# A change to a kernel

A Trainium2 kernel in Tile. Each change is traced through the code before it is run; then its result is given, and at the end why.

## The inputs

From the reference program:

~~~python
D_MODEL = 1024
BATCH = 1
SEQ = 512
DEPTH = 2
N_META = 16
S5_GROUP = 16
S5_GROUPS = D_MODEL // S5_GROUP
S5_STATE = 64
N_HEADS = 16
HEAD_DIM = D_MODEL // N_HEADS
D_FF = ((8 * D_MODEL + 3 * 256 - 1) // (3 * 256)) * 256
Q_BLOCK = 128
N_A_LAYERS = DEPTH // 2
N_B_LAYERS = DEPTH - N_A_LAYERS
RMS_EPS = 1e-6
DT_MIN = 1e-3
DT_MAX = 1e-1
kernel_name = "s5_yoco_stickbreaking_hybrid"
_drawn_inputs = setup_inputs
def setup_inputs(seed: int = 0) -> dict:
    key = jax.random.key(seed)
    ks = jax.random.split(key, 24)
    f32 = jnp.float32
    G, P, C = S5_GROUPS, S5_STATE, S5_GROUP
    HD = N_HEADS * HEAD_DIM
    x = jax.random.normal(ks[0], (BATCH, SEQ, D_MODEL), f32)
    meta_tokens = jax.random.normal(ks[1], (N_META, D_MODEL), f32)
    norm_mix = 1.0 + 0.02 * jax.random.normal(ks[2], (DEPTH, D_MODEL), f32)
    norm_ffn = 1.0 + 0.02 * jax.random.normal(ks[3], (DEPTH, D_MODEL), f32)
    n_idx = jnp.arange(P, dtype=f32)
    s5_a_re = -0.5 + 0.01 * jax.random.normal(ks[4], (N_A_LAYERS, G, P), f32)
    s5_a_im = math.pi * n_idx + 0.01 * jax.random.normal(ks[5], (N_A_LAYERS, G, P), f32)
    s5_log_dt = jax.random.uniform(ks[6], (N_A_LAYERS, G), f32, math.log(DT_MIN), math.log(DT_MAX))
    s5_b_re = jax.random.normal(ks[7], (N_A_LAYERS, G, P, C), f32) * (2 * C) ** -0.5
    s5_b_im = jax.random.normal(ks[8], (N_A_LAYERS, G, P, C), f32) * (2 * C) ** -0.5
    s5_c_re = jax.random.normal(ks[9], (N_A_LAYERS, G, C, P), f32) * P ** -0.5
    s5_c_im = jax.random.normal(ks[10], (N_A_LAYERS, G, C, P), f32) * P ** -0.5
    s5_d = jax.random.normal(ks[11], (N_A_LAYERS, D_MODEL), f32)
    s5_w_glu = jax.random.normal(ks[12], (N_A_LAYERS, D_MODEL, 2 * D_MODEL), f32) * D_MODEL ** -0.5
    norm_kv = 1.0 + 0.02 * jax.random.normal(ks[13], (D_MODEL,), f32)
    w_kv = jax.random.normal(ks[14], (D_MODEL, 2 * HD), f32) * D_MODEL ** -0.5
    w_q = jax.random.normal(ks[15], (N_B_LAYERS, D_MODEL, HD), f32) * D_MODEL ** -0.5
    w_o = jax.random.normal(ks[16], (N_B_LAYERS, HD, D_MODEL), f32) * HD ** -0.5
    w_ffn_in = jax.random.normal(ks[17], (DEPTH, D_MODEL, 2 * D_FF), f32) * D_MODEL ** -0.5
    w_ffn_out = jax.random.normal(ks[18], (DEPTH, D_FF, D_MODEL), f32) * D_FF ** -0.5
    norm_final = 1.0 + 0.02 * jax.random.normal(ks[19], (D_MODEL,), f32)
    return {"x": x, "meta_tokens": meta_tokens, "norm_mix": norm_mix, "norm_ffn": norm_ffn,
            "s5_a_re": s5_a_re, "s5_a_im": s5_a_im, "s5_log_dt": s5_log_dt,
            "s5_b_re": s5_b_re, "s5_b_im": s5_b_im, "s5_c_re": s5_c_re, "s5_c_im": s5_c_im,
            "s5_d": s5_d, "s5_w_glu": s5_w_glu, "norm_kv": norm_kv, "w_kv": w_kv,
            "w_q": w_q, "w_o": w_o, "w_ffn_in": w_ffn_in, "w_ffn_out": w_ffn_out,
            "norm_final": norm_final}
def setup_inputs(seed=0):
    import zlib
    import numpy as np
    out = dict(_drawn_inputs(seed))
    spreads = {}
    factors = {'norm_mix': 5.137,
     'norm_ffn': 2.989,
     's5_a_re': 8.0,
     'norm_kv': 4.878,
     'norm_final': 2.846}
    for name, (base, spread) in spreads.items():
        noise = np.random.default_rng([zlib.crc32(name.encode()), seed]).standard_normal(out[name].shape)
        drawn = base * np.exp(spread * noise) if base else spread * noise
        out[name] = __import__('jax').numpy.asarray(drawn.astype(out[name].dtype))
    for name, factor in factors.items():
        out[name] = (out[name] * factor).astype(out[name].dtype)
    return out
~~~

## The kernel

This version passes the check below. Parts that the changes do not touch are left out, as marked.

~~~python
import math
from contextlib import ExitStack
import numpy as np
import concourse.bass as bass
import concourse.tile as tile
from concourse import mybir
from concourse._compat import with_exitstack
F32 = mybir.dt.float32
F32R = mybir.dt.float32r
BF16 = mybir.dt.bfloat16
I32 = mybir.dt.int32
ACTF = mybir.ActivationFunctionType
ALU = mybir.AluOpType
PSUM = bass.MemoryType.PSUM
DRAM = bass.MemoryType.DRAM
D = 1024
KD = D // 128
NTOK = 528
NREAL = 512
T = 8
NCH = NTOK // T
NG = 64
NPAIR = NG // 2
NST = 64
# ... lines 25 to 30 stand in the diff
EPS = 1e-6
MAGIC = 12582912.0
# ... lines 33 to 39 stand in the diff
    base = ctx.enter_context(tc.tile_pool(name="base", bufs=1))
    raw_p = ctx.enter_context(tc.tile_pool(name="wraw", bufs=3))
    wh_p = ctx.enter_context(tc.tile_pool(name="wh", bufs=3))
    wl_p = ctx.enter_context(tc.tile_pool(name="wl", bufs=3))
    rs_p = ctx.enter_context(tc.tile_pool(name="rs", bufs=1))
    x_p = ctx.enter_context(tc.tile_pool(name="xs", bufs=1))
    dram = ctx.enter_context(tc.tile_pool(name="dram", bufs=2, space=DRAM))
    h = [base.tile([128, NTOK], F32, tag=f"h{k}", name=f"h{k}") for k in range(KD)]
    gv = base.tile([128, 7, KD], F32, tag="gv", name="gv")
    ident = base.tile([128, 128], F32, tag="ident", name="ident")
    ones = base.tile([128, 128], F32, tag="ones", name="ones")
    epsc = base.tile([128, 1], F32, tag="epsc", name="epsc")
    steps = []
    def add_w(src, n, kt):
        for f in range(n):
            k0 = 0
            while k0 < kt:
# ... lines 57 to 63 stand in the diff
        steps.append((w_kv, hp, 0, KD))
        steps.append((w_q, hp, 0, KD))
        steps.append((w_kv, KD + hp, 0, KD))
    add_w(w_o, KD, KD)
    add_w(w_in1, 2 * KF, KD)
    add_w(w_out1, KD, KF)
    raws, splits = {}, {}
    state = {"load": 0, "split": 0, "use": 0}
    def w_load(n):
        while state["load"] <= min(n, len(steps) - 1):
            i = state["load"]
            src, f, k0, nk = steps[i]
            r = raw_p.tile([128, 8, 128], F32, tag="raw", name=f"raw{i}")
            sp.dma_start(out=r[:, 0:nk, :], in_=src[f, :, k0 * 128:(k0 + nk) * 128].rearrange("p (k m) -> p k m", m=128))
            raws[i] = r
            state["load"] += 1
    def w_split(n):
        while state["split"] <= min(n, len(steps) - 1):
            i = state["split"]
            w_load(i + 2)
            src, f, k0, nk = steps[i]
            r = raws.pop(i)[:, 0:nk, :]
            wh = wh_p.tile([128, 8, 128], F32R, tag="wh", name=f"wh{i}")
            wl = wl_p.tile([128, 8, 128], F32R, tag="wl", name=f"wl{i}")
            act.activation(out=wh[:, 0:nk, :], in_=r, func=ACTF.Copy)
            dve.tensor_tensor(out=wl[:, 0:nk, :], in0=r, in1=wh[:, 0:nk, :], op=ALU.subtract)
            splits[i] = (wh, wl)
            state["split"] += 1
    def w_next():
# ... lines 93 to 95 left out
        return splits.pop(i), steps[i][3], steps[i][2]
    def mm_steps(ps, xh, xl, cols, first=True, last=True):
        (wh, wl), nk, k0 = w_next()
        for k in range(nk):
            kk = k0 + k
            for j, (w, x) in enumerate(((wh, xh), (wh, xl), (wl, xh))):
                for (pc, c0, n) in cols:
                    pe.matmul(ps[pc][:, 0:n], lhsT=w[:, k, :], rhs=x[kk][:, c0:c0 + n],
                              start=(first and k == 0 and j == 0), stop=(last and k == nk - 1 and j == 2))
            yield
    def mm_tile(ps, xh, xl, cols, first=True, last=True):
        for _ in mm_steps([ps[:, 0], ps[:, 1]], xh, xl, cols, first, last):
            pass
    COLS_A = [(0, 0, 264), (1, 264, 264)]
    def x_tiles(tag, n):
        a = [x_p.tile([128, n], F32R, tag=f"{tag}h{k}", name=f"{tag}h{k}") for k in range(KD)]
        b = [x_p.tile([128, n], F32R, tag=f"{tag}l{k}", name=f"{tag}l{k}") for k in range(KD)]
        return a, b
    def split_x(k, xh, xl, n, gain):
        if gain is None:
            act.activation(out=xh[k], in_=h[k][:, 0:n], func=ACTF.Copy)
            dve.tensor_tensor(out=xl[k], in0=h[k][:, 0:n], in1=xh[k], op=ALU.subtract)
        else:
            g = gv[:, gain, k:k + 1]
            act.activation(out=xh[k], in_=h[k][:, 0:n], func=ACTF.Copy, scale=g)
            dve.scalar_tensor_tensor(out=xl[k], in0=h[k][:, 0:n], scalar=g, in1=xh[k], op0=ALU.mult, op1=ALU.subtract)
    def ssq_add(k, ssq, n, eng=None):
        e = eng or pool
        if k == 0:
            e.tensor_tensor(out=ssq, in0=h[k][:, 0:n], in1=h[k][:, 0:n], op=ALU.mult)
        else:
            sq = rs_p.tile([128, NTOK], F32, tag="sq", name="sq")
            e.tensor_tensor(out=sq[:, 0:n], in0=h[k][:, 0:n], in1=h[k][:, 0:n], op=ALU.mult)
            e.tensor_tensor(out=ssq, in0=ssq, in1=sq[:, 0:n], op=ALU.add)
# ... lines 130 to 141 stand in the diff
        v, t = tmp
        for j in range(2):
            pe.matmul(ps[j][:, 0:m], lhsT=ones, rhs=ssq[:, j * m:(j + 1) * m], start=True, stop=True)
        for j in range(2):
            dve.tensor_scalar(out=v[:, j * m:(j + 1) * m], in0=ps[j][:, 0:m], scalar1=1.0 / D, scalar2=EPS, op0=ALU.mult, op1=ALU.add)
        rn, v, t = r[:, 0:n], v[:, 0:n], t[:, 0:n]
        act.preload_act_table_set("natural_log_exp_and_others")
        act.activation(out=t, in_=v, func=ACTF.Ln)
        act.activation(out=rn, in_=t, func=ACTF.Exp, scale=-0.5)
        dve.tensor_tensor(out=t, in0=rn, in1=rn, op=ALU.mult)
        dve.tensor_tensor(out=t, in0=t, in1=v, op=ALU.mult)
        dve.tensor_scalar(out=t, in0=t, scalar1=-0.5, scalar2=1.5, op0=ALU.mult, op1=ALU.add)
        dve.tensor_tensor(out=rn, in0=rn, in1=t, op=ALU.mult)
        return r
    sp.dma_start(out=gv, in_=gvec)
    dve.memset(ones, 1.0)
# ... lines 158 to 173 stand in the diff
        rev = s5.tile([NCH, NCH], F32, tag="rev", name="rev")
        with tc.tile_pool(name="init", bufs=1) as ini:
            def sm(tag, shape=(128, NPAIR), dt=F32):
# ... lines 177 to 196 stand in the diff
                n = sm(f"{tg}n")
                p = sm(f"{tg}p")
                dve.tensor_scalar(out=x, in0=x, scalar1=-87.0, scalar2=88.0, op0=ALU.max, op1=ALU.min)
                dve.tensor_scalar(out=t, in0=x, scalar1=1.4426950408889634, scalar2=MAGIC + 127.0, op0=ALU.mult, op1=ALU.add)
                dve.tensor_scalar(out=n, in0=t, scalar1=MAGIC + 127.0, scalar2=None, op0=ALU.subtract)
                dve.scalar_tensor_tensor(out=x, in0=n, scalar=-0.693359375, in1=x, op0=ALU.mult, op1=ALU.add)
                dve.scalar_tensor_tensor(out=x, in0=n, scalar=2.12194440e-4, in1=x, op0=ALU.mult, op1=ALU.add)
                dve.tensor_scalar(out=t.bitcast(I32), in0=t.bitcast(I32), scalar1=23, scalar2=None, op0=ALU.logical_shift_left)
                dve.tensor_scalar(out=p, in0=x, scalar1=1.0 / 5040, scalar2=None, op0=ALU.mult)
                for c in (1.0 / 720, 1.0 / 120, 1.0 / 24, 1.0 / 6, 0.5, 1.0):
                    dve.scalar_tensor_tensor(out=p, in0=p, scalar=c, in1=x, op0=ALU.add, op1=ALU.mult)
                dve.scalar_tensor_tensor(out=dst, in0=p, scalar=1.0, in1=t, op0=ALU.add, op1=ALU.mult)
            dt = sm("dt")
            ang = sm("ang")
            kq = sm("kq")
            ph = sm("ph", (128, T + 1, NPAIR), I32)
            phc = sm("phc", (128, NCH, NPAIR), I32)
            pha = sm("pha", (128, NCH, NPAIR))
            hpi = sm("hpi", (128, 1))
            mg = sm("mg", (128, T + 1, NPAIR))
            xa = sm("xa")
            pool.memset(ph[:, 0, :], 0)
            pool.memset(phc[:, 0, :], 0)
            dve.memset(hpi, math.pi / 2)
# ... lines 221 to 226 stand in the diff
                dve.scalar_tensor_tensor(out=ang, in0=kq, scalar=c, in1=ang, op0=ALU.mult, op1=ALU.add)
            dve.tensor_scalar(out=ang, in0=ang, scalar1=4294967296.0 / (2 * math.pi), scalar2=2147483520.0, op0=ALU.mult, op1=ALU.min)
            dve.tensor_scalar(out=ph[:, 1, :], in0=ang, scalar1=-2147483520.0, scalar2=None, op0=ALU.max)
            def int_powers(p, cnt):
                n = 2
                while n < cnt:
                    m = min(n, cnt - n)
                    pool.tensor_tensor(out=p[:, n, :], in0=p[:, n // 2, :], in1=p[:, n // 2, :], op=ALU.add)
                    if m > 1:
                        pool.tensor_tensor(out=p[:, n + 1:n + m, :], in0=p[:, 1:m, :],
                                           in1=p[:, n:n + 1, :].to_broadcast([128, m - 1, NPAIR]), op=ALU.add)
                    n += m
# ... lines 239 to 245 stand in the diff
                m = n // 2
# ... lines 247 to 265 stand in the diff
            fi = sm("fi")
            am1 = sm("am1")
            dve.tensor_tensor(out=den, in0=are, in1=are, op=ALU.mult)
            dve.tensor_tensor(out=t0, in0=aim, in1=aim, op=ALU.mult)
            dve.tensor_tensor(out=den, in0=den, in1=t0, op=ALU.add)
            dve.reciprocal(out=den, in_=den)
            dve.tensor_scalar(out=am1, in0=pr[:, 0, 1, :], scalar1=1.0, scalar2=None, op0=ALU.subtract)
            a_i = pr[:, 1, 1, :]
            dve.tensor_tensor(out=fr, in0=am1, in1=are, op=ALU.mult)
            dve.tensor_tensor(out=t0, in0=a_i, in1=aim, op=ALU.mult)
            dve.tensor_tensor(out=fr, in0=fr, in1=t0, op=ALU.add)
            dve.tensor_tensor(out=fr, in0=fr, in1=den, op=ALU.mult)
            dve.tensor_tensor(out=fi, in0=a_i, in1=are, op=ALU.mult)
# ... lines 279 to 346 stand in the diff
            m = mtile[o % 2]
# ... lines 348 to 385 stand in the diff
            dve.tensor_tensor(out=t1, in0=v, in1=cb, op=ALU.mult)
            dve.tensor_tensor(out=t2, in0=v, in1=sb, op=ALU.mult)
            dve.tensor_tensor(out=t1[:, 0], in0=t1[:, 0], in1=t2[:, 1], op=ALU.add)
# ... lines 389 to 417 stand in the diff
            for b in range(2):
                act.activation(out=zf.rearrange("p a s -> p s a")[:, 4 * b:4 * b + 4], in_=zp[:, b, 0:4 * NCH].rearrange("p (s a) -> p s a", s=4), func=ACTF.Gelu_apprx_tanh)
# ... lines 420 to 438 stand in the diff
        m = n // 2
        with ExitStack() as fx:
            hp_ = fx.enter_context(tc.tile_pool(name="hid", bufs=1))
            ft = fx.enter_context(tc.tile_pool(name="ft", bufs=2))
            psum = fx.enter_context(tc.tile_pool(name="psF", bufs=4, space=PSUM))
            def bank2(name):
                return psum.tile([128, 2, 512], F32, tag="b2", name=name)
# ... lines 446 to 448 left out
            for f in range(KF):
                if len(cols) == 2:
                    pg, pu = bank2("pg"), bank2("pu")
                    mm_tile(pg, xh, xl, cols)
                    mm_tile(pu, xh, xl, cols)
                    ga, ua = pg[:, :, 0:m], pu[:, :, 0:m]
                    shp = lambda t: t.rearrange("p (a b) -> p a b", a=2)
                else:
                    pgu = bank2("pgu")
# ... lines 458 to 461 left out
                if rstd is None:
                    rp = bank2("rp")
                    rstd = make_rstd([rp[:, 0], rp[:, 1]], ssq, n, [ft.tile([128, n], F32, tag=x, name=x) for x in ("g", "s")])
                rv = shp(rstd[:, 0:n])
                g_ = ft.tile([128, n], F32, tag="g", name="g")
                s_ = ft.tile([128, n], F32, tag="s", name="s")
                dve.tensor_tensor(out=shp(g_), in0=ga, in1=rv, op=ALU.mult)
                act.activation(out=s_, in_=g_, func=ACTF.Silu)
                pool.tensor_tensor(out=s_, in0=s_, in1=rstd[:, 0:n], op=ALU.mult)
                dve.tensor_tensor(out=shp(s_), in0=shp(s_), in1=ua, op=ALU.mult)
                act.activation(out=hh[f], in_=s_, func=ACTF.Copy)
                dve.tensor_tensor(out=hl[f], in0=s_, in1=hh[f], op=ALU.subtract)
            for d in range(KD):
                ps = bank2("po")
                c = cols
                mm_tile(ps, hh, hl, c, True, False)
                mm_tile(ps, hh, hl, c, False, False)
                mm_tile(ps, hh, hl, c, False, True)
                if len(cols) == 2:
                    hv = h[d][:, 0:n].rearrange("p (a b) -> p a b", a=2)
                    dve.tensor_tensor(out=hv, in0=hv, in1=ps[:, :, 0:m], op=ALU.add)
# ... lines 483 to 494 left out
    with ExitStack() as ax:
        ac = ax.enter_context(tc.tile_pool(name="ac", bufs=1))
        qk = ax.enter_context(tc.tile_pool(name="qk", bufs=2))
        pz = ax.enter_context(tc.tile_pool(name="pz", bufs=2, space=PSUM))
        pw = ax.enter_context(tc.tile_pool(name="pw", bufs=2, space=PSUM))
        pj = ax.enter_context(tc.tile_pool(name="pj", bufs=3, space=PSUM))
        pp = ax.enter_context(tc.tile_pool(name="pp", bufs=1, space=PSUM))
# ... lines 502 to 506 left out
        sp.dma_start(out=mtmp[:, 0:128], in_=c_mask)
# ... lines 508 to 511 left out
        of = [ac.tile([128, NREAL], F32, tag=f"of{k}", name=f"of{k}") for k in range(KD)]
# ... lines 513 to 517 left out
        def proj_k(hp):
            ps = [bank(pj, "pj"), bank(pj, "pj")]
            yield from mm_steps(ps, kvh, kvl, COLS_A)
            if not rb:
                rp = [bank(pz, "z"), bank(pz, "z")]
                rb.append(make_rstd(rp, ssq2, NTOK, [ac.tile([128, NTOK], F32, tag=x, name=x) for x in ("kf", "ob")]))
# ... lines 524 to 532 left out
        def proj_q(hp):
            ps = bank(pj, "pj")
# ... lines 535 to 546 left out
        def proj_v(hp):
            ps = [bank(pj, "pj"), bank(pj, "pj")]
# ... lines 549 to 556 left out
            s0 = vp0.rearrange("p (k e x) -> p k e x", k=4, e=2)
            s1 = vp1[0:16, 0:128].rearrange("p (e x) -> p e x", e=2)
# ... lines 559 to 623 left out
        def att_pv(hd):
            hp, hh_ = divmod(hd, 2)
            ps = bank(pp, "pv")
# ... lines 627 to 653 left out
        def o_steps(d):
            ps = bank(pj, "pj")
            yield from mm_steps([ps], oh, ol, [(0, 0, NREAL)])
            opend.append((d, ps))
        def all_steps():
            for hp in range(KD):
# ... lines 660 to 666 left out
                yield from proj_v(hp)
        steps_it = all_steps()
        for w in range(2 * KD + 3):
            ev = micro(w)
            for s_ in range(12):
                next(steps_it, None)
                for e in ev.get(s_, []):
                    e()
            if w == 2 * KD:
                for k in range(6):
                    osplit(k)
        for k in range(6, KD):
            osplit(k)
        for d in range(KD):
            for _ in o_steps(d):
                pass
            _, ps = opend.pop()
            dve.tensor_tensor(out=h[d][:, 0:NREAL], in0=h[d][:, 0:NREAL], in1=ps, op=ALU.add)
            ssq_add(d, ssq3, NREAL)
    x2h, x2l = x_tiles("x", NREAL)
    for d in range(KD):
# ... lines 688 to 690 left out
    with tc.tile_pool(name="fin", bufs=3) as fin, tc.tile_pool(name="psE", bufs=1, space=PSUM) as psE:
        rp = psE.tile([128, 2, 512], F32, tag="rp", name="rp")
        r = make_rstd([rp[:, 0], rp[:, 1]], ssq4, NREAL, [fin.tile([128, NREAL], F32, tag="o", name="o") for _ in range(2)])
        for d in range(KD):
            t = fin.tile([128, NREAL], F32, tag="o", name="o")
            dve.scalar_tensor_tensor(out=t, in0=h[d][:, 0:NREAL], scalar=gv[:, G_FIN, d:d + 1], in1=r[:, 0:NREAL], op0=ALU.mult, op1=ALU.mult)
            sp.dma_start(out=out[d], in_=t)
def _build(tc, *args):
    with tc.manual_schedule():
        trunk_kernel(tc, *args)
def _pack(i):
    f = np.float32
    a = {k: np.asarray(v) for k, v in i.items()}
    tok = np.concatenate([a["meta_tokens"], a["x"][0]], 0)
    c = np.ascontiguousarray
    o = {}
    o["xt"] = c(tok.reshape(NCH, T, D)[:, ::-1])
    o["xu"] = c(tok.reshape(NCH, T, NG, CH)[:, ::-1].transpose(1, 3, 2, 0).reshape(128, NG, NCH))
    o["xn"] = c(tok[::-1].T.reshape(KD, 128, NTOK).transpose(1, 0, 2))
    def gp(m):
        m = m.reshape((NPAIR, 2, NST) + m.shape[2:])
# ... lines 712 to 721 stand in the diff
    o["c_rev"] = c(np.eye(NCH, dtype=f)[::-1])
    o["c_i16"] = c(np.tile(np.eye(CH, dtype=f), (8, 1)))
    q, k = np.meshgrid(np.arange(128), np.arange(128), indexing="ij")
    o["c_mask"] = np.where(k <= q, f(-1e30), f(0)).astype(f)
    def pw(w, order=None):
        kt, n = w.shape[0] // 128, w.shape[1] // 128
        p = w.reshape(kt, 128, n, 128).transpose(2, 1, 0, 3).reshape(n, 128, kt * 128)
# ... lines 729 to 731 left out
    o["w_glu"] = pw(a["s5_w_glu"][0], inter(KD))
    o["w_in0"] = pw(a["w_ffn_in"][0], inter(KF))
    o["w_out0"] = pw(a["w_ffn_out"][0])
    o["w_kv"] = pw(a["w_kv"])
    o["w_q"] = pw(a["w_q"][0])
    o["w_o"] = pw(a["w_o"][0])
# ... lines 738 to 744 stand in the diff
    import concourse.tile as _tile
    from concourse import mybir as _mybir
    from concourse.bass_utils import run_bass_kernel_spmd as _run
    nc = _bacc.Bacc("TRN2", target_bir_lowering=False, num_devices=1)
    packed = _pack(inputs)
    arrays, args = {}, []
    for name in _ORDER:
        arrays[f"in_{name}"] = packed[name]
        args.append(nc.dram_tensor(f"in_{name}", packed[name].shape, _mybir.dt.float32, kind="ExternalInput").ap())
    args.append(nc.dram_tensor("out_0", (KD, 128, NREAL), _mybir.dt.float32, kind="ExternalOutput").ap())
# ... lines 755 to 758 left out
    return np.ascontiguousarray(got.reshape(D, NREAL)[:, ::-1].T)[None]
~~~

## The check

Each version is built for the chip and then run in the instruction-level simulator with its race detector on. The run must end, and the outputs must be finite and agree with the reference within bounds. A version can fail by a data race, a semaphore race, a deadlock, NaN or inf, wrong values, a read of memory that it has not written, or a refusal by the build. The simulator fills memory that was never written with NaN and refuses most reads of bytes that still belong to an earlier tile. Tile gives a tile its slot at its first write; tiles of one tag take their slots in the order in which the code first writes them, while other ready work may be reordered; a deadlock over slots is found when the kernel is built.

## Change 1, to the kernel above

~~~diff
--- before.py
+++ after.py
@@ -25,6 +25,8 @@
 CH = 16
 NH = 16
 AHEAD = 2
+N1F = 8
+N1K = 4
 HD = 64
 DFF = 2816
 KF = DFF // 128
@@ -33,7 +35,7 @@
 G_MIX0, G_FFN0, G_KV, G_MIX1, G_FFN1, G_FIN, G_D = range(7)
 OFF = {0: 0, 1: 128, 2: 256, 3: 384}
 @with_exitstack
-def trunk_kernel(ctx, tc, xt, xu, xn, prm, bw, cw, gu, gvec, c_id, c_rev, c_i16, c_mask,
+def trunk_kernel(ctx, tc, xt, xu, xn, prm, octp, gvec, c_id, c_rev, c_i16, c_mask,
                  w_glu, w_in0, w_out0, w_kv, w_q, w_o, w_in1, w_out1, out):
     nc = tc.nc
     pe, dve, act, pool, sp = nc.tensor, nc.vector, nc.scalar, nc.gpsimd, nc.sync
@@ -57,7 +59,10 @@
                 nk = min(8, kt - k0)
                 steps.append((src, f, k0, nk))
                 k0 += nk
-    add_w(w_glu, 2 * KD, KD)
+    for f in range(N1F):
+        steps.append((w_glu, f, 0, N1K))
+    for f in range(2 * KD):
+        steps.append((w_glu, f, N1K if f < N1F else 0, KD - N1K if f < N1F else KD))
     add_w(w_in0, 2 * KF, KD)
     add_w(w_out0, KD, KF)
     for hp in range(KD):
@@ -130,12 +135,6 @@
     def new_ssq(n):
         t = rs_p.tile([128, NTOK], F32, tag="ssq", name="ssq")
         return t[:, 0:n]
-    def newton_rsqrt(r, v, t):
-        dve.reciprocal(out=r, in_=r)
-        dve.tensor_tensor(out=t, in0=r, in1=r, op=ALU.mult)
-        dve.tensor_tensor(out=t, in0=t, in1=v, op=ALU.mult)
-        dve.tensor_scalar(out=t, in0=t, scalar1=-0.5, scalar2=1.5, op0=ALU.mult, op1=ALU.add)
-        dve.tensor_tensor(out=r, in0=r, in1=t, op=ALU.mult)
     def make_rstd(ps, ssq, n, tmp):
         m = n // 2
         r = rs_p.tile([128, NTOK], F32, tag="rstd", name="rstd")
@@ -158,16 +157,18 @@
     dve.memset(epsc, EPS)
     with ExitStack() as s5x:
         s5 = s5x.enter_context(tc.tile_pool(name="s5", bufs=1))
-        psum = s5x.enter_context(tc.tile_pool(name="psA", bufs=4, space=PSUM))
+        psum = s5x.enter_context(tc.tile_pool(name="psA", bufs=3, space=PSUM))
+        pstg = s5x.enter_context(tc.tile_pool(name="psS", bufs=2, space=PSUM))
         def bank2(name):
             return psum.tile([128, 2, 512], F32, tag="b2", name=name)
+        def bank1(name):
+            return pstg.tile([128, 512], F32, tag="b1", name=name)
         ct = s5.tile([128, NPAIR, NCH], F32, tag="ct", name="ct")
         st = s5.tile([128, NPAIR, NCH], F32, tag="st", name="st")
-        dec = s5.tile([128, NPAIR, NCH], F32, tag="dec", name="dec")
-        bt = s5.tile([128, 2, NPAIR, CH], F32, tag="bt", name="bt")
-        bblk = s5.tile([128, 2, NPAIR, 32], F32, tag="bblk", name="bblk")
-        cc = s5.tile([128, 2, NPAIR, CH], F32, tag="cc", name="cc")
         pr = s5.tile([128, 2, T + 1, NPAIR], F32, tag="pr", name="pr")
+        y1 = s5.tile([128, T + 1, NPAIR, 2], F32, tag="y1", name="y1")
+        y2 = s5.tile([128, T + 1, NPAIR, 2], F32, tag="y2", name="y2")
+        m8 = s5.tile([128, NPAIR], F32, tag="m8", name="m8")
         rsu = s5.tile([128, NCH], F32, tag="rsu", name="rsu")
         dg = s5.tile([128, KD], F32, tag="dg", name="dg")
         i16 = s5.tile([128, CH], F32, tag="i16", name="i16")
@@ -177,20 +178,12 @@
                 return ini.tile(list(shape), dt, tag=tag, name=tag)
             pm = sm("pm", (128, 3, NPAIR))
             act.dma_start(out=pm, in_=prm)
-            craw = sm("craw", (128, 2, NPAIR, CH))
-            gut = sm("gut", (128, NPAIR, CH))
             xtt = sm("xtt", (NCH, T, D))
-            for j in range(2):
-                sp.dma_start(out=xtt[:, 4 * j:4 * j + 4, :], in_=xt[:, 4 * j:4 * j + 4, :])
-            act.dma_start(out=bt, in_=bw)
-            act.dma_start(out=craw, in_=cw)
-            act.dma_start(out=gut, in_=gu)
+            for j in range(4):
+                sp.dma_start(out=xtt[:, 2 * j:2 * j + 2, :], in_=xt[:, 2 * j:2 * j + 2, :])
             act.dma_start(out=ident, in_=c_id)
             act.dma_start(out=rev, in_=c_rev)
             act.dma_start(out=i16, in_=c_i16)
-            for k in range(KD):
-                sp.dma_start(out=h[k], in_=xn[:, k, :])
-            w_load(1)
             are, aim, ldt = pm[:, 0, :], pm[:, 1, :], pm[:, 2, :]
             def exp_poly(dst, x, tg):
                 t = sm(f"{tg}t")
@@ -221,6 +214,7 @@
             dve.memset(mg[:, 0, :], 1.0)
             exp_poly(dt, ldt, "ea")
             dve.tensor_tensor(out=ang, in0=dt, in1=aim, op=ALU.mult)
+            dve.tensor_tensor(out=xa, in0=dt, in1=are, op=ALU.mult)
             dve.tensor_scalar(out=kq, in0=ang, scalar1=0.15915494309189535, scalar2=MAGIC, op0=ALU.mult, op1=ALU.add)
             dve.tensor_scalar(out=kq, in0=kq, scalar1=MAGIC, scalar2=None, op0=ALU.subtract)
             for c in (-6.28125, -0.0019350051879882812, -3.0199159819e-07):
@@ -239,7 +233,6 @@
             int_powers(ph, T + 1)
             pool.tensor_copy(phc[:, 1, :], ph[:, T, :])
             int_powers(phc, NCH)
-            dve.tensor_tensor(out=xa, in0=dt, in1=are, op=ALU.mult)
             exp_poly(mg[:, 1, :], xa, "eb")
             n = 2
             while n <= T:
@@ -247,19 +240,27 @@
                 dve.tensor_tensor(out=mg[:, m + 1:n + 1, :], in0=mg[:, 1:m + 1, :],
                                   in1=mg[:, m:m + 1, :].to_broadcast([128, m, NPAIR]), op=ALU.mult)
                 n *= 2
+            ss = sm("ss", (NCH, T))
+            sqj = sm("sqj", (NCH, D))
+            def square(j):
+                act.activation(out=sqj, in_=xtt[:, j, :], func=ACTF.Square, accum_out=ss[:, j:j + 1])
             sc = float(np.nextafter(np.float32(2 * math.pi / 4294967296.0), np.float32(0)))
             cs = sm("cs", (128, T + 1, NPAIR))
             sn = sm("sn", (128, T + 1, NPAIR))
+            for j in range(3):
+                square(j)
             act.activation(out=sn, in_=ph, func=ACTF.Sin, scale=sc)
             act.activation(out=cs, in_=ph, func=ACTF.Abs)
             act.activation(out=cs, in_=cs, func=ACTF.Sin, scale=-sc, bias=hpi)
             dve.tensor_tensor(out=pr[:, 0], in0=mg, in1=cs, op=ALU.mult)
             dve.tensor_tensor(out=pr[:, 1], in0=mg, in1=sn, op=ALU.mult)
-            act.activation(out=pha, in_=phc, func=ACTF.Abs)
-            act.activation(out=ct, in_=pha.rearrange("p c a -> p a c"), func=ACTF.Sin, scale=-sc, bias=hpi)
-            act.activation(out=st, in_=phc.rearrange("p c a -> p a c"), func=ACTF.Sin, scale=sc)
-            act.activation(out=dec, in_=mg[:, T, :].unsqueeze(2).to_broadcast([128, NPAIR, NCH]), func=ACTF.Copy)
-            pool.memset(dec[:, :, 0:1], 0.0)
+            dve.tensor_copy(m8, mg[:, T, :])
+            for j in range(3, T):
+                square(j)
+            for a0, a1 in ((0, 8), (8, NPAIR)):
+                act.activation(out=pha[:, :, a0:a1], in_=phc[:, :, a0:a1], func=ACTF.Abs)
+                act.activation(out=ct[:, a0:a1], in_=pha[:, :, a0:a1].rearrange("p c a -> p a c"), func=ACTF.Sin, scale=-sc, bias=hpi)
+                act.activation(out=st[:, a0:a1], in_=phc[:, :, a0:a1].rearrange("p c a -> p a c"), func=ACTF.Sin, scale=sc)
             den = sm("den")
             t0 = sm("t0")
             fr = sm("fr")
@@ -279,68 +280,120 @@
             dve.tensor_tensor(out=t0, in0=am1, in1=aim, op=ALU.mult)
             dve.tensor_tensor(out=fi, in0=fi, in1=t0, op=ALU.subtract)
             dve.tensor_tensor(out=fi, in0=fi, in1=den, op=ALU.mult)
-            def bc(x):
-                return x.unsqueeze(2).to_broadcast([128, NPAIR, CH])
-            tcc = sm("tcc", (128, NPAIR, CH))
-            dve.tensor_tensor(out=cc[:, 0], in0=craw[:, 0], in1=bc(fr), op=ALU.mult)
-            dve.tensor_tensor(out=tcc, in0=craw[:, 1], in1=bc(fi), op=ALU.mult)
-            dve.tensor_tensor(out=cc[:, 0], in0=cc[:, 0], in1=tcc, op=ALU.subtract)
-            dve.tensor_tensor(out=cc[:, 1], in0=craw[:, 0], in1=bc(fi), op=ALU.mult)
-            dve.tensor_tensor(out=tcc, in0=craw[:, 1], in1=bc(fr), op=ALU.mult)
-            dve.tensor_tensor(out=cc[:, 1], in0=cc[:, 1], in1=tcc, op=ALU.add)
-            dve.tensor_tensor(out=bt, in0=bt, in1=gut.unsqueeze(1).to_broadcast([128, 2, NPAIR, CH]), op=ALU.mult)
-            pool.memset(bblk, 0.0)
-            pool.tensor_copy(bblk[0:64, :, :, 0:CH], bt[0:64])
-            pool.tensor_copy(bblk[64:128, :, :, CH:2 * CH], bt[64:128])
+            def fb(x):
+                return x.unsqueeze(1).to_broadcast([128, T + 1, NPAIR])
+            qr = sm("qr", (128, T + 1, NPAIR))
+            qi = sm("qi", (128, T + 1, NPAIR))
+            qt = sm("qt", (128, T + 1, NPAIR))
+            dve.tensor_tensor(out=qr, in0=pr[:, 0], in1=fb(fr), op=ALU.mult)
+            dve.tensor_tensor(out=qt, in0=pr[:, 1], in1=fb(fi), op=ALU.mult)
+            dve.tensor_tensor(out=qr, in0=qr, in1=qt, op=ALU.subtract)
+            dve.tensor_tensor(out=qi, in0=pr[:, 0], in1=fb(fi), op=ALU.mult)
+            dve.tensor_tensor(out=qt, in0=pr[:, 1], in1=fb(fr), op=ALU.mult)
+            dve.tensor_tensor(out=qi, in0=qi, in1=qt, op=ALU.add)
+            for g2 in range(2):
+                a = slice(64 * g2, 64 * g2 + 64)
+                act.activation(out=y1[0:64, :, :, g2], in_=qr[a], func=ACTF.Copy)
+                act.activation(out=y1[64:128, :, :, g2], in_=qi[a], func=ACTF.Copy, scale=-1.0)
+                act.activation(out=y2[0:64, :, :, g2], in_=qi[a], func=ACTF.Copy, scale=-1.0)
+                act.activation(out=y2[64:128, :, :, g2], in_=qr[a], func=ACTF.Copy, scale=-1.0)
             dve.tensor_tensor(out=dg, in0=gv[:, G_D, :], in1=gv[:, G_MIX0, :], op=ALU.mult)
-            ss = sm("ss", (NCH, T))
-            sqj = sm("sqj", (NCH, D))
             vv = sm("vv", (NCH, T))
             tt = sm("tt", (NCH, T))
+            rr = sm("rr", (NCH, T))
             rx = sm("rx", (NCH, T, CH))
-            for j in range(T):
-                act.activation(out=sqj, in_=xtt[:, j, :], func=ACTF.Square, accum_out=ss[:, j:j + 1])
             dve.tensor_scalar(out=vv, in0=ss, scalar1=1.0 / D, scalar2=EPS, op0=ALU.mult, op1=ALU.add)
-            act.activation(out=ss, in_=vv, func=ACTF.Sqrt)
-            newton_rsqrt(ss, vv, tt)
-            dve.tensor_copy(rx, ss.unsqueeze(2).to_broadcast([NCH, T, CH]))
-            rps = bank2("rps")
-            pe.matmul(rps[:, 0, 0:NCH], lhsT=rx.rearrange("a b c -> a (b c)"), rhs=ident[0:NCH, 0:NCH], start=True, stop=True)
-            dve.tensor_copy(rsu, rps[:, 0, 0:NCH])
+            dve.tensor_scalar(out=tt.bitcast(I32), in0=vv.bitcast(I32), scalar1=1, scalar2=None, op0=ALU.logical_shift_right)
+            dve.tensor_scalar(out=rr.bitcast(I32), in0=tt.bitcast(I32), scalar1=-1.0, scalar2=float(0x5F3759DF), op0=ALU.mult, op1=ALU.add)
+            for _ in range(3):
+                dve.tensor_tensor(out=tt, in0=rr, in1=rr, op=ALU.mult)
+                dve.scalar_tensor_tensor(out=tt, in0=tt, scalar=-0.5, in1=vv, op0=ALU.mult, op1=ALU.mult)
+                dve.scalar_tensor_tensor(out=rr, in0=tt, scalar=1.5, in1=rr, op0=ALU.add, op1=ALU.mult)
+            dve.tensor_copy(rx, rr.unsqueeze(2).to_broadcast([NCH, T, CH]))
+            rps = bank1("rps")
+            pe.matmul(rps[:, 0:NCH], lhsT=rx.rearrange("a b c -> a (b c)"), rhs=ident[0:NCH, 0:NCH], start=True, stop=True)
+            dve.tensor_copy(rsu, rps[:, 0:NCH])
         oc = s5x.enter_context(tc.tile_pool(name="oct", bufs=1))
         oc2 = s5x.enter_context(tc.tile_pool(name="oct2", bufs=2))
         mtile = [oc.tile([128, 8, 128], F32, tag=f"m{i}", name=f"m{i}") for i in range(2)]
-        stile = [oc.tile([128, 2, 4, NCH + 1], F32, tag=f"s{i}", name=f"s{i}") for i in range(2)]
+        stile = [oc.tile([128, 4, 2, NCH + 1], F32, tag=f"s{i}", name=f"s{i}") for i in range(2)]
         for i in range(2):
             pool.memset(mtile[i], 0.0)
             pool.memset(stile[i][:, :, :, 0:1], 0.0)
         zh, zl = x_tiles("x", NTOK)
-        oo, et, uu = {}, {}, {}
-        def pb(o, comp, s0, s1):
-            return pr[:, comp, s0:s1, 4 * o:4 * o + 4].rearrange("p s a -> p a s").unsqueeze(3).to_broadcast([128, 4, s1 - s0, CH])
-        def vb(x, o, comp, n):
-            return x[:, comp, 4 * o:4 * o + 4, :].unsqueeze(2).to_broadcast([128, 4, n, CH])
-        def tables(o):
+        opd, uu, ett_, oo, stg, vps, ysbs = {}, {}, {}, {}, {}, {}, {}
+        def loads(o):
+            p = oc2.tile([128, 704], F32, tag="op", name="op")
+            sp.dma_start(out=p, in_=octp[o])
             u = oc2.tile([128, 8, NCH], F32, tag="u", name="u")
             sp.dma_start(out=u, in_=xu[:, 8 * o:8 * o + 8, :])
-            ot = oc2.tile([128, 2, 4, T + 1, CH], F32, tag="ot", name="ot")
-            tmp = oc.tile([128, 4, T + 1, CH], F32, tag="tmp", name="tmp")
+            opd[o], uu[o] = p, u
+        def pb(o, comp):
+            return pr[:, comp, 1:T, 4 * o:4 * o + 4].rearrange("p s a -> p a s").unsqueeze(3).to_broadcast([128, 4, T - 1, CH])
+        def e_stage(o):
+            p = opd[o]
+            s_ = bank1("stg")
+            stg[o] = s_
+            b_ = s_[:, 0:128].rearrange("p (e q c) -> p e q c", e=2, q=4)
+            dve.tensor_tensor(out=b_, in0=p[:, 0:128].rearrange("p (e q c) -> p e q c", e=2, q=4),
+                              in1=p[:, 128:192].rearrange("p (q c) -> p q c", q=4).unsqueeze(1).to_broadcast([128, 2, 4, CH]), op=ALU.mult)
+            act.activation(out=s_[:, 128:384], in_=p[:, 192:448], func=ACTF.Copy)
+            pool.tensor_tensor(out=uu[o], in0=uu[o], in1=rsu.unsqueeze(1).to_broadcast([128, 8, NCH]), op=ALU.mult)
+            et = oc.tile([128, 2, 4, T, CH], F32, tag="e", name="e")
+            act.activation(out=et[:, :, :, 0, :], in_=b_, func=ACTF.Copy)
+            n = T - 1
+            def vb(e):
+                return b_[:, e].unsqueeze(2).to_broadcast([128, 4, n, CH])
+            ta = oc.tile([128, 4, n, CH], F32, tag="ta", name="ta")
+            tb = oc.tile([128, 4, n, CH], F32, tag="tb", name="tb")
+            dve.tensor_tensor(out=et[:, 0, :, 1:], in0=vb(0), in1=pb(o, 0), op=ALU.mult)
+            dve.tensor_tensor(out=ta, in0=vb(1), in1=pb(o, 1), op=ALU.mult)
+            pool.tensor_tensor(out=et[:, 0, :, 1:], in0=et[:, 0, :, 1:], in1=ta, op=ALU.subtract)
+            dve.tensor_tensor(out=et[:, 1, :, 1:], in0=vb(0), in1=pb(o, 1), op=ALU.mult)
+            dve.tensor_tensor(out=tb, in0=vb(1), in1=pb(o, 0), op=ALU.mult)
+            pool.tensor_tensor(out=et[:, 1, :, 1:], in0=et[:, 1, :, 1:], in1=tb, op=ALU.add)
+            return et
+        def e_trans(o, et):
+            ep = bank2("ep")
+            for e in range(2):
+                for q in range(4):
+                    pe.transpose(ep[:, e, 128 * q:128 * q + 128], et[:, e, q].rearrange("p s c -> p (s c)"), ident)
+            ett = oc.tile([128, 2, 4, 128], F32, tag="et", name="et")
+            for e in range(2):
+                act.activation(out=ett[:, e], in_=ep[:, e].rearrange("p (q m) -> p q m", q=4), func=ACTF.Copy)
+            ett_[o] = ett
+        def v_mm(o):
+            ett, u = ett_.pop(o), uu[o]
+            vp = bank2("vp")
+            for e in range(2):
+                for g in range(8):
+                    q, g2 = divmod(g, 2)
+                    pe.matmul(vp[64 * g2:64 * g2 + 64, e, q * NCH:(q + 1) * NCH], lhsT=ett[:, e, q, 64 * g2:64 * g2 + 64],
+                              rhs=u[:, g, :], start=True, stop=True)
+            vps[o] = vp
+        def o_stage(o):
+            c_ = stg.pop(o)
             n = T + 1
-            dve.tensor_tensor(out=ot[:, 0], in0=vb(cc, o, 0, n), in1=pb(o, 0, 0, n), op=ALU.mult)
-            dve.tensor_tensor(out=tmp, in0=vb(cc, o, 1, n), in1=pb(o, 1, 0, n), op=ALU.mult)
-            dve.tensor_tensor(out=ot[:, 0], in0=ot[:, 0], in1=tmp, op=ALU.subtract)
-            dve.tensor_tensor(out=ot[:, 1], in0=vb(cc, o, 0, n), in1=pb(o, 1, 0, n), op=ALU.mult)
-            tmp = oc.tile([128, 4, T + 1, CH], F32, tag="tmp", name="tmp")
-            dve.tensor_tensor(out=tmp, in0=vb(cc, o, 1, n), in1=pb(o, 0, 0, n), op=ALU.mult)
-            dve.scalar_tensor_tensor(out=ot[:, 1], in0=ot[:, 1], scalar=-1.0, in1=tmp, op0=ALU.mult, op1=ALU.subtract)
+            def xb(i):
+                return c_[:, 128 + 128 * i:256 + 128 * i].rearrange("p (g c) -> p g c", g=8).unsqueeze(2).to_broadcast([128, 8, n, CH])
+            def yb(y):
+                return y[:, :, 4 * o:4 * o + 4, :].rearrange("p s q e -> p (q e) s").unsqueeze(3).to_broadcast([128, 8, n, CH])
+            ot = oc2.tile([128, 8, n, CH], F32, tag="ot", name="ot")
+            to = oc.tile([128, 8, n, CH], F32, tag="to", name="to")
+            dve.tensor_tensor(out=ot, in0=xb(0), in1=yb(y1), op=ALU.mult)
+            dve.tensor_tensor(out=to, in0=xb(1), in1=yb(y2), op=ALU.mult)
+            pool.tensor_tensor(out=ot, in0=ot, in1=to, op=ALU.add)
             oo[o] = ot
-            rp = bank2("rp")
+        def r_mm(o):
+            ot, p = oo[o], opd.pop(o)
+            bb = p[:, 448:704].rearrange("p (g c) -> p g c", g=8)
+            rp = bank1("rp")
             for q in range(4):
-                for e in range(2):
-                    pe.matmul(rp[32 * q:32 * q + 32, 0, 0:128], lhsT=bblk[:, e, 4 * o + q, :],
-                              rhs=ot[:, e, q, 0:T, :].rearrange("p s c -> p (s c)"), start=(e == 0), stop=(e == 1))
-            rsb = oc2.tile([128, T * CH], F32, tag="rsb", name="rsb")
-            act.activation(out=rsb, in_=rp[:, 0, 0:128], func=ACTF.Copy)
+                for g2 in range(2):
+                    pe.matmul(rp[32 * q:32 * q + 32, 0:128], lhsT=bb[:, 2 * q + g2, :],
+                              rhs=ot[:, 2 * q + g2, 0:T, :].rearrange("p s c -> p (s c)"), start=(g2 == 0), stop=(g2 == 1))
+            rsb = oc.tile([128, T * CH], F32, tag="rsb", name="rsb")
+            act.activation(out=rsb, in_=rp[:, 0:128], func=ACTF.Copy, scale=gv[:, G_MIX0, o:o + 1])
             dve.scalar_tensor_tensor(out=rsb[:, 0:CH], in0=i16, scalar=dg[:, o:o + 1], in1=rsb[:, 0:CH], op0=ALU.mult, op1=ALU.add)
             rd = dram.tile([CH, 8, T * CH], F32, tag="rd", name="rd")
             sp.dma_start(out=rd.rearrange("c g k -> g c k"), in_=rsb)
@@ -348,38 +401,14 @@
             for j in range(T):
                 s = T - 1 - j
                 sp.dma_start(out=m[CH * s:CH * s + CH, :, CH * j:], in_=rd[:, :, 0:(T - j) * CH])
-            e_t = oc.tile([128, 2, 4, T, CH], F32, tag="e", name="e")
-            tmp = oc.tile([128, 4, T + 1, CH], F32, tag="tmp", name="tmp")[:, :, 0:T - 1, :]
-            n = T - 1
-            for e in range(2):
-                act.activation(out=e_t[:, e, :, 0, :], in_=bt[:, e, 4 * o:4 * o + 4, :], func=ACTF.Copy)
-            dve.tensor_tensor(out=e_t[:, 0, :, 1:], in0=vb(bt, o, 0, n), in1=pb(o, 0, 1, T), op=ALU.mult)
-            dve.tensor_tensor(out=tmp, in0=vb(bt, o, 1, n), in1=pb(o, 1, 1, T), op=ALU.mult)
-            dve.tensor_tensor(out=e_t[:, 0, :, 1:], in0=e_t[:, 0, :, 1:], in1=tmp, op=ALU.subtract)
-            dve.tensor_tensor(out=e_t[:, 1, :, 1:], in0=vb(bt, o, 0, n), in1=pb(o, 1, 1, T), op=ALU.mult)
-            tmp = oc.tile([128, 4, T + 1, CH], F32, tag="tmp", name="tmp")[:, :, 0:T - 1, :]
-            dve.tensor_tensor(out=tmp, in0=vb(bt, o, 1, n), in1=pb(o, 0, 1, T), op=ALU.mult)
-            dve.tensor_tensor(out=e_t[:, 1, :, 1:], in0=e_t[:, 1, :, 1:], in1=tmp, op=ALU.add)
-            ep = bank2("ep")
-            for e in range(2):
-                for q in range(4):
-                    pe.transpose(ep[:, e, 128 * q:128 * q + 128], e_t[:, e, q].rearrange("p s c -> p (s c)"), ident)
-            ett = oc2.tile([128, 2, 4, 128], F32, tag="et", name="et")
-            act.activation(out=ett, in_=ep.rearrange("p e (q m) -> p e q m", q=4), func=ACTF.Copy)
-            et[o] = ett
-            dve.tensor_tensor(out=u, in0=u, in1=rsu.unsqueeze(1).to_broadcast([128, 8, NCH]), op=ALU.mult)
-            uu[o] = u
-        def run(o):
-            u, ett, ot = uu.pop(o), et.pop(o), oo.pop(o)
-            vp = bank2("vp")
-            for e in range(2):
-                for g in range(8):
-                    q, g2 = divmod(g, 2)
-                    pe.matmul(vp[64 * g2:64 * g2 + 64, e, q * NCH:(q + 1) * NCH], lhsT=ett[:, e, q, 64 * g2:64 * g2 + 64],
-                              rhs=u[:, g, :], start=True, stop=True)
+        def rot(o):
+            vp = vps.pop(o)
             v = vp[:, :, 0:4 * NCH].rearrange("p e (q c) -> p e q c", q=4)
             cb = ct[:, 4 * o:4 * o + 4, :].unsqueeze(1).to_broadcast([128, 2, 4, NCH])
             sb = st[:, 4 * o:4 * o + 4, :].unsqueeze(1).to_broadcast([128, 2, 4, NCH])
+            dec = oc.tile([128, 4, NCH], F32, tag="dec", name="dec")
+            act.activation(out=dec, in_=m8[:, 4 * o:4 * o + 4].unsqueeze(2).to_broadcast([128, 4, NCH]), func=ACTF.Copy)
+            pool.memset(dec[:, :, 0:1], 0.0)
             def t4(tag):
                 return oc.tile([128, 2, 4, NCH], F32, tag=tag, name=tag)
             t1, t2 = t4("t1"), t4("t2")
@@ -389,29 +418,32 @@
             dve.tensor_tensor(out=t1[:, 1], in0=t1[:, 1], in1=t2[:, 0], op=ALU.subtract)
             w = t4("w")
             for e in range(2):
-                dve.tensor_tensor_scan(out=w[:, e].rearrange("p a c -> p (a c)"), data0=dec[:, 4 * o:4 * o + 4, :].rearrange("p a c -> p (a c)"),
+                dve.tensor_tensor_scan(out=w[:, e].rearrange("p a c -> p (a c)"), data0=dec.rearrange("p a c -> p (a c)"),
                                        data1=t1[:, e].rearrange("p a c -> p (a c)"), initial=0.0, op0=ALU.mult, op1=ALU.add)
             t1, t2 = t4("t1"), t4("t2")
             dve.tensor_tensor(out=t1, in0=w, in1=cb, op=ALU.mult)
             dve.tensor_tensor(out=t2, in0=w, in1=sb, op=ALU.mult)
             s = stile[o % 2]
-            dve.tensor_tensor(out=s[:, 0, :, 1:], in0=t1[:, 0], in1=t2[:, 1], op=ALU.subtract)
-            dve.tensor_tensor(out=s[:, 1, :, 1:], in0=t1[:, 1], in1=t2[:, 0], op=ALU.add)
+            for g2 in range(2):
+                a = slice(64 * g2, 64 * g2 + 64)
+                dve.tensor_tensor(out=s[0:64, :, g2, 1:], in0=t1[a, 0], in1=t2[a, 1], op=ALU.subtract)
+                dve.tensor_tensor(out=s[64:128, :, g2, 1:], in0=t1[a, 1], in1=t2[a, 0], op=ALU.add)
+        def y_mm(o):
+            u, ot, m, s = uu.pop(o), oo.pop(o), mtile[o % 2], stile[o % 2]
             yp = bank2("yp")
-            m = mtile[o % 2]
-            for g in range(8):
-                q, g2 = divmod(g, 2)
-                yo = yp[0:NCH, g2, 128 * q:128 * q + 128]
-                pe.matmul(yo, lhsT=u[:, g, :], rhs=m[:, g, :], start=True, stop=False)
-                for e in range(2):
-                    pe.matmul(yo, lhsT=s[64 * g2:64 * g2 + 64, e, q, 0:NCH],
-                              rhs=ot[64 * g2:64 * g2 + 64, e, q, 1:, :].rearrange("p s c -> p (s c)"),
-                              start=False, stop=(e == 1))
-            ysb = oc2.tile([NCH, T, 8, CH], F32, tag="ysb", name="ysb")
+            ysb = oc.tile([NCH, T, 8, CH], F32, tag="ysb", name="ysb")
             for b in range(2):
-                act.activation(out=ysb.rearrange("p t (q b) c -> p b q t c", b=2)[:, b], in_=yp[0:NCH, b].rearrange("p (q t c) -> p q t c", q=4, t=T), func=ACTF.Copy)
+                for g in range(4 * b, 4 * b + 4):
+                    q, g2 = divmod(g, 2)
+                    yo = yp[0:NCH, b, 128 * (g % 4):128 * (g % 4) + 128]
+                    pe.matmul(yo, lhsT=u[:, g, :], rhs=m[:, g, :], start=True, stop=False)
+                    pe.matmul(yo, lhsT=s[:, q, g2, 0:NCH], rhs=ot[:, g, 1:, :].rearrange("p s c -> p (s c)"), start=False, stop=True)
+                act.activation(out=ysb.rearrange("p t (b g) c -> p b g t c", b=2)[:, b], in_=yp[0:NCH, b].rearrange("p (g t c) -> p g t c", g=4, t=T), func=ACTF.Copy)
+            ysbs[o] = ysb
+        def z_out(o):
+            ysb = ysbs.pop(o)
             zp = bank2("zp")
-            for t in range(T):
+            for t in range(T - 1, -1, -1):
                 s_ = T - 1 - t
                 pe.transpose(zp[:, s_ // 4, (s_ % 4) * NCH:(s_ % 4 + 1) * NCH], ysb[:, t].rearrange("p g c -> p (g c)"), rev)
             zf = oc.tile([128, NCH, T], F32, tag="zf", name="zf")
@@ -420,19 +452,60 @@
             zff = zf.rearrange("p a s -> p (a s)")
             act.activation(out=zh[o], in_=zff, func=ACTF.Copy)
             dve.tensor_tensor(out=zl[o], in0=zff, in1=zh[o], op=ALU.subtract)
-        tables(0)
-        for o in range(KD):
-            if o + 1 < KD:
-                tables(o + 1)
-            run(o)
+        part = []
+        def glu1():
+            for f in range(N1F):
+                ps = bank2("pg1")
+                yield from mm_steps([ps[:, 0], ps[:, 1]], zh, zl, COLS_A)
+                t = s5.tile([128, 2, 264], F32, tag=f"part{f}", name=f"part{f}")
+                act.activation(out=t, in_=ps[:, :, 0:264], func=ACTF.Copy)
+                part.append(t)
+        g1 = glu1()
+        def fill(n):
+            for _ in range(n):
+                next(g1, None)
+        loads(0)
+        loads(1)
+        for k in range(KD):
+            sp.dma_start(out=h[k], in_=xn[:, k, :])
+        for i in range(-1, KD + 2):
+            a, b = i + 1, i - 1
+            fl = i >= N1K + 1
+            if 0 <= a < KD:
+                et = e_stage(a)
+            if 0 <= b < KD:
+                y_mm(b)
+            if fl:
+                fill(4)
+            if 0 <= a < KD:
+                e_trans(a, et)
+            if 0 <= i < KD:
+                rot(i)
+            if fl:
+                fill(4)
+            if 0 <= b < KD:
+                z_out(b)
+            if 0 <= a < KD:
+                v_mm(a)
+                o_stage(a)
+                r_mm(a)
+                if a + 2 < KD:
+                    loads(a + 2)
+        fill(1000)
         ssq = new_ssq(NTOK)
         for f in range(KD):
             pv, pg = bank2("pv"), bank2("pg")
             mm_tile(pv, zh, zl, COLS_A)
             mm_tile(pg, zh, zl, COLS_A)
-            sg = oc2.tile([128, 2, 264], F32, tag="sg", name="sg")
-            act.activation(out=sg, in_=pg[:, :, 0:264], func=ACTF.Sigmoid)
-            dve.tensor_tensor(out=sg, in0=sg, in1=pv[:, :, 0:264], op=ALU.mult)
+            sg = oc2.tile([128, 2, 264], F32, tag="u", name="sg")
+            if 2 * f < N1F:
+                dve.tensor_tensor(out=part[2 * f + 1], in0=part[2 * f + 1], in1=pg[:, :, 0:264], op=ALU.add)
+                act.activation(out=sg, in_=part[2 * f + 1], func=ACTF.Sigmoid)
+                dve.tensor_tensor(out=part[2 * f], in0=part[2 * f], in1=pv[:, :, 0:264], op=ALU.add)
+                dve.tensor_tensor(out=sg, in0=sg, in1=part[2 * f], op=ALU.mult)
+            else:
+                act.activation(out=sg, in_=pg[:, :, 0:264], func=ACTF.Sigmoid)
+                dve.tensor_tensor(out=sg, in0=sg, in1=pv[:, :, 0:264], op=ALU.mult)
             pool.tensor_tensor(out=h[f], in0=h[f], in1=sg.rearrange("p a b -> p (a b)"), op=ALU.add)
             ssq_add(f, ssq, NTOK)
     def ffn(xh, xl, n, cols, ssq, gain_out, ssq_out, xo):
@@ -712,10 +785,20 @@
         return m.transpose((1, 2, 0) + tuple(range(3, m.ndim))).reshape((128, NPAIR) + m.shape[3:])
     ldt = np.broadcast_to(a["s5_log_dt"][0][:, None], (NG, NST))
     o["prm"] = c(np.stack([gp(a["s5_a_re"][0]), gp(a["s5_a_im"][0]), gp(ldt)], 1))
-    o["bw"] = c(np.stack([gp(a["s5_b_re"][0]), gp(a["s5_b_im"][0])], 1))
-    o["cw"] = c(np.stack([gp(a["s5_c_re"][0].transpose(0, 2, 1)), gp(a["s5_c_im"][0].transpose(0, 2, 1))], 1))
+    br, bi = a["s5_b_re"][0], a["s5_b_im"][0]
+    cr, ci = a["s5_c_re"][0].transpose(0, 2, 1), a["s5_c_im"][0].transpose(0, 2, 1)
     g0 = np.broadcast_to(a["norm_mix"][0].reshape(NG, 1, CH), (NG, NST, CH))
-    o["gu"] = c(gp(g0))
+    bw = np.stack([gp(br), gp(bi)], 1)
+    gu = gp(g0)
+    def dup(x, y):
+        return np.concatenate([x.transpose(1, 0, 2), y.transpose(1, 0, 2)], 0)
+    c1, c2, b2 = dup(cr, cr), dup(ci, ci), dup(br, bi)
+    bb = np.zeros((128, NG, 2, CH), f)
+    bb[:, 0::2, 0], bb[:, 1::2, 1] = b2[:, 0::2], b2[:, 1::2]
+    o["octp"] = c(np.stack([np.concatenate([
+        bw[:, :, 4 * k:4 * k + 4].reshape(128, 128), gu[:, 4 * k:4 * k + 4].reshape(128, 64),
+        c1[:, 8 * k:8 * k + 8].reshape(128, 128), c2[:, 8 * k:8 * k + 8].reshape(128, 128),
+        bb[:, 8 * k:8 * k + 8].reshape(128, 256)], 1) for k in range(KD)]))
     vecs = [a["norm_mix"][0], a["norm_ffn"][0], a["norm_kv"], a["norm_mix"][1], a["norm_ffn"][1], a["norm_final"], a["s5_d"][0]]
     o["gvec"] = c(np.stack([v.reshape(KD, 128).T for v in vecs], 1))
     o["c_id"] = np.eye(128, dtype=f)
@@ -738,7 +821,7 @@
     o["w_in1"] = pw(a["w_ffn_in"][1], inter(KF))
     o["w_out1"] = pw(a["w_ffn_out"][1])
     return o
-_ORDER = ["xt", "xu", "xn", "prm", "bw", "cw", "gu", "gvec", "c_id", "c_rev", "c_i16", "c_mask",
+_ORDER = ["xt", "xu", "xn", "prm", "octp", "gvec", "c_id", "c_rev", "c_i16", "c_mask",
           "w_glu", "w_in0", "w_out0", "w_kv", "w_q", "w_o", "w_in1", "w_out1"]
 def kernel(**inputs):
     import concourse.bacc as _bacc
~~~

### Trace

1. Inventory of the diff.
- Constants `N1F=8`, `N1K=4`. `bw`, `cw`, `gu` become `octp`.
- GLU weight steps: 8 half steps (k 0..3) first, then 16 steps, the first 8 of them with `k0=4`.
- `newton_rsqrt` is removed. PSUM is psA 3x2 banks plus psS 2x1. `dec`, `bt`, `bblk`, `cc` go; `y1`, `y2`, `m8` arrive.
- `w_load(1)` is removed and the `h` loads move later. Squares move, and an integer-seeded rsqrt on DVE appears.
- `tables`/`run` split into `loads`, `e_stage`, `e_trans`, `v_mm`, `o_stage`, `r_mm`, `rot`, `y_mm`, `z_out`.
- `glu1` fills PE between stages. `sg` takes tag `u`. `_pack` builds `octp`.

2. Weight steps. `glu1` draws steps 0..7, each nk=4, k0=0. Then `mm_tile(pv)` for f=0 draws w_glu f=0 with k0=4, nk=4, so kk runs 4..7. Parts 2f and 2f+1 match the interleaved v and g columns. For f>=4 the steps are full, and `2 * f < N1F` selects the same border. Consistent.

3. rsqrt. `tt` is bits>>1, about 5e8. Multiplying by -1.0 and adding 1.597e9 in fp32 loses under about 128 in the bit pattern, a tiny relative seed error. Three Newton trips, `tt = -0.5*rr*rr*vv` and `rr = (tt+1.5)*rr`, reach fp32 accuracy. `ss` is complete after the squares for j=0..2 and 3..7.

4. Algebra of `ot`. Rows 0..63: `y1=qr`, `y2=-qi` give cr*qr-ci*qi. Rows 64..127: `y1=-qi`, `y2=-qr` give -(cr*qi+ci*qr). These are the old planes 0 and 1. `(q e)` merges strides 2 and 1 into the group index, matching `c1[:, 8k:8k+8]`. In `r_mm`, partition 32q+16g2+c is channel 128o+p, so `scale=gv[:, G_MIX0, o:o+1]` replaces the removed `gut` factor. Values agree.

5. Operand rules. `e_stage` reads `b_` from PSUM and `pb` from SBUF, one PSUM input. `o_stage` pairs PSUM `xb` with SBUF `yb`. Pool touches only `et`, `ta`, `tb`, `uu`, `ot`, `to`, `dec`, all SBUF. In `rot`, `t1[a,0]` and `t2[a,1]` start in one quadrant, so the Trainium skill's hang condition for two SBUF inputs in different quadrants is absent.

6. PSUM accumulation. In `r_mm` the quadrant-q pair has start at g2=0 and stop at g2=1, one group at a time per quadrant. In `y_mm` each group finishes before the next start clears the bank's bits. The Trainium skill's PSUM page says start clears bits, not data, so finished columns stay.

7. PSUM slots. 3*2+2=8 banks. b2 at i=6: vp(6) is held, an unevacuated pg1 is held, and yp takes the third. `fill` first emits the copy of the old pg1, then the new one. ep needs yp gone, and the ACT copies free it. `rot` frees vp before zp and vp(7). Tag b1 goes rps, stg0, rp0, stg1 in turn, each freed. No cycle here.

8. SBUF in bytes. Base, weights, rs and x are about 95,200. s5 including eight `part` tiles of 2,112 is about 41,500. oct is about 43,000 and oct2 is 2*(2816+2112+4608)=19,072. The total of about 199,000 is below about 212,800. With `init` in place of the oct pools the sum is about 202,000. Fits.

9. `zh` readiness. `fl` holds from i=5. `z_out(3)` was emitted at i=4, so kk 0..3 exist. Closed by `fl = i >= N1K + 1`.

10. Tag `u`, 2 slots. `loads(a + 2)` is emitted in trip i=a-1, right after `r_mm(a)`. But u(a) is last read by `y_mm(a)`, in trip i=a+1 (`b = i - 1`). So the DMA into u(a+2) waits on PE work two trips later. Tag `op` differs: its last reader, `r_mm(a)`, is already emitted.

11. First trip: i=-1 emits the u(2) DMA on SP, waiting on `y_mm(0)` at i=1. Does `y_mm(0)` need an SP transfer queued behind u(2)? Its m(0) DMAs were emitted in `r_mm(0)`, before `loads(2)`. The m(1) DMAs behind it serve `y_mm(1)`. `e_stage(2)` is emitted before `y_mm(0)` and Pool waits there for u(2), but `y_mm(0)` needs nothing of Pool after that point. It drains.

12. Middle trip, i=4: a=5, `loads(7)`. The u(7) DMA sits on SP and needs u(5), whose last reader is `y_mm(5)` at i=6. Trip i=5 has `fl` true, so PE order is `y_mm(4)`, `fill(4)`, `e_trans(6)`, `fill(4)`, `z_out(4)`, `v_mm(6)`, `r_mm(6)`, then `y_mm(5)` at i=6. The first `fill` calls `w_next` for the first time.

13. Is any weight already loaded? The line `w_load(1)` was removed, and no other printed caller precedes `glu1`. Inside `w_split`, `w_load(i + 2)` issues `sp.dma_start(out=r[:, 0:nk, :], ...)`, on SP, behind u(7). The cycle is: u(7) waits for `y_mm(5)`; `y_mm(5)` is behind the fill matmuls on PE; these wait for `wh`/`wl` from raw0; raw0's DMA is behind u(7) on SP. The Trainium skill's DMA page states that the semaphore wait happens on the issuing sequencer before dispatch, so a blocked u(7) blocks raw0.

14. Could reordering break it? raw0 has free slots and is otherwise ready, so a scheduler that moves ready DMAs past u(7) would dissolve the cycle. `_build` runs under `tc.manual_schedule()`, and the fills are placed by hand, which suggests code order is kept on each engine. That behaviour is not printed, so this remains the uncertainty. Lines 93 to 95 of `w_next` are left out, but they run only from the first fill.

15. Last trips: `loads(8)` is barred by `a + 2 < KD`, and i=8, 9 only drain. `sg` reuses u slots after `y_mm(7)`. These add nothing.

16. Weighing: values, operands, banks and space close. The one open cycle is SP u(7), PE `y_mm(5)`, PE fill, SP raw0. If the code's order per engine holds, it is met on every run. The forecast is a deadlock over the `u` slot; a pass would rest on weight DMAs being moved ahead of u(7).

Verdict before the run: it deadlocks (chance of passing: 37 in 100).

### Result

The version deadlocked.

~~~text
DeadlockException: Deadlock detected!
Tile u_1006 (needed by I-1007, InstDMACopy from kernel.py::329) is waiting for a slot of tag 'u' (without tag= or offset=, a tile's tag is its name) of pool 'oct2' (bufs=2); all of that tag's slots are held by u_750, u_878.
If the tiles on a line above must be live at the same time, raise bufs= for their tag or give some of them another tag.
  line 838, in kernel: with _tile.TileContext(nc) as tc:
~~~

## Trying a fix

Step 13 found it. By the spacing of their names, u_1006 is likely u(7), and the holders u_750 and u_878 are u(5) and u(6). A third u slot makes u(7) wait for `y_mm(4)`, ahead of every fill; preloading raw0 alone leaves later weight DMAs behind u(7).

~~~diff
--- before.py
+++ after.py
@@ -316,4 +316,5 @@
         oc = s5x.enter_context(tc.tile_pool(name="oct", bufs=1))
         oc2 = s5x.enter_context(tc.tile_pool(name="oct2", bufs=2))
+        oc3 = s5x.enter_context(tc.tile_pool(name="oct3", bufs=3))
         mtile = [oc.tile([128, 8, 128], F32, tag=f"m{i}", name=f"m{i}") for i in range(2)]
         stile = [oc.tile([128, 4, 2, NCH + 1], F32, tag=f"s{i}", name=f"s{i}") for i in range(2)]
@@ -326,5 +327,5 @@
             p = oc2.tile([128, 704], F32, tag="op", name="op")
             sp.dma_start(out=p, in_=octp[o])
-            u = oc2.tile([128, 8, NCH], F32, tag="u", name="u")
+            u = oc3.tile([128, 8, NCH], F32, tag="u", name="u")
             sp.dma_start(out=u, in_=xu[:, 8 * o:8 * o + 8, :])
             opd[o], uu[o] = p, u
@@ -498,5 +499,5 @@
             mm_tile(pv, zh, zl, COLS_A)
             mm_tile(pg, zh, zl, COLS_A)
-            sg = oc2.tile([128, 2, 264], F32, tag="u", name="sg")
+            sg = oc3.tile([128, 2, 264], F32, tag="u", name="sg")
             if 2 * f < N1F:
                 dve.tensor_tensor(out=part[2 * f + 1], in0=part[2 * f + 1], in1=pg[:, :, 0:264], op=ALU.add)
~~~

With three slots u(7) reuses u(4), whose last reader `y_mm(4)` stands before the first `fill(4)` in trip 5, so raw0 and the later weight DMAs can follow on SP. No later u load exists. The third slot adds 2,112 bytes, about 201,000 of about 212,800 in all. The remaining risk is a fault in the fills or the seeded rsqrt that the deadlock hid; the bank and slot orders recounted close, so a pass is likely. Chance of passing: 82 in 100.

The patched version passed the check.

The run confirms that a third `u` slot removes the deadlock and that nothing behind it fails the check; the patched version was not run on a chip. The patch cures the fault for the check. It keeps the interleaved fills and adds no order, giving up one slot of 2,112 bytes. The three hunks were tested only together, and which octets the numbered tiles belong to remains a reading that the pass does not test.

## Why change 1 failed

The rule comes from the code and the message: under an order kept on each queue, a slot's release must not lie behind work that needs a later DMA on the waiting queue. In the starting kernel all `run(o)` calls preceded the use of the GLU weights, so no octet's release stood behind a matmul that needed one.

On a chip. The build stops while the instructions are being ordered, so no program exists and nothing reaches a chip.

The trace in hindsight. Steps 10 to 13 decided it, and they hold. Step 5 says that Pool touches only the tiles it lists. It omits, among others, `rsu`, `mtile`, `stile`, `ph`, `phc`, `sg` and `h`, which are in SBUF too, so its conclusion stands. Recounted: step 8's sums come to 198,644 and, with `init`, 201,368 bytes without padding, both below about 212,800; the patched version's third slot raises the first to 200,756. Step 7's 3*2+2=8 banks holds, and step 11's early trips drain because `y_mm(0)` needs no later SP transfer. Step 14 rested on a guess, that `manual_schedule` keeps ready DMAs behind `u(7)`; the deadlock bears the guess out. It also named the left-out `w_next` lines, which run only from the first fill.

To carry over. When weight-consuming matmuls are interleaved into a pipeline under manual order, find for each prefetch the trip that emits the last reader of the slot it reuses. If matmuls placed before that reader on its own queue need a DMA issued later on the prefetch's queue, the order closes a cycle.
